# Two-layer block: RWKV recurrence, attention, pooling and feed-forward networks

A Trainium2 kernel in raw Bass, and a series of changes to it. Each change is traced through the code, then its result is given.

The kernel runs a two-layer block over 512 tokens of width 1024, with an RWKV-style recurrence and attention in the first layer, pooling and attention in the second, and a feed-forward network after each. Most weights arrive in units of 2048 columns in `raw`; the Pool engine splits each into `Wh` and `Wl`, and `mm3` forms a product from three matmuls on the high and low parts. PE works on bank pairs of one PSUM tensor `ps`, which ACT and DVE evacuate into SBUF buffers that the phases overlay by address. Dependencies between engines are hand-written semaphore counts, such as `pair_full` against `pair_taken` for a bank pair, and `Order` makes an engine wait for its own instruction. The recurrence runs in `Fori(0, 4)` loops on PE, ACT and DVE with two head pairs per trip, and the feed-forward sums collect in `Y`.

## The inputs

The reference program's inputs, by name, type and shape:

~~~text
x: float32 [1, 512, 1024]
rel_bias: float32 [32, 12]
norm_mix_pre: float32 [1, 1024]
norm_mix_post: float32 [1, 1024]
norm_ffn_pre: float32 [1, 1024]
norm_ffn_post: float32 [1, 1024]
w_in: float32 [1, 1024, 7680]
b_gate: float32 [1, 2048]
shift_mu: float32 [1, 3328]
w0: float32 [1, 1024]
w_w2: float32 [1, 64, 1024]
a0: float32 [1, 1024]
w_a2: float32 [1, 64, 1024]
w_g2: float32 [1, 128, 1024]
k_k: float32 [1, 1024]
k_a: float32 [1, 1024]
r_k: float32 [1, 16, 64]
ln_x_w: float32 [1, 1024]
ln_x_b: float32 [1, 1024]
w_att_branch: float32 [1, 256, 1024]
w_rwkv_branch: float32 [1, 1024, 1024]
w_out: float32 [1, 1024, 1024]
w_ffn1: float32 [1, 1024, 4096]
w_ffn2: float32 [1, 4096, 1024]
norm_mix_2: float32 [1, 1024]
w_in_2: float32 [1, 1024, 3328]
w_pool_group_2: float32 [1, 4, 128, 128]
pool_scale_2: float32 [1, 512]
sink_2: float32 [1, 8]
w_pool_branch_2: float32 [1, 512, 1024]
w_attn_branch_2: float32 [1, 512, 1024]
w_out_2: float32 [1, 1024, 1024]
norm_ffn_2: float32 [1, 1024]
w_ffn_gate_2: float32 [1, 1024, 2816]
w_ffn_up_2: float32 [1, 1024, 2816]
w_ffn_down_2: float32 [1, 2816, 1024]
norm_final_2: float32 [1024]
~~~

## The kernel

This version passes the check below. Parts that the changes do not touch are left out, as marked.

~~~python
import math
from contextlib import ExitStack
import numpy as np
import concourse.bass as bass
from concourse import mybir
F32 = mybir.dt.float32
F32R = mybir.dt.float32r
I32 = mybir.dt.int32
ACT = mybir.ActivationFunctionType
ALU = mybir.AluOpType
AX = mybir.AxisListType
P = 128
T = 512
NT = T // P
D = 1024
KT = D // P
HD = 64
UNIT = 2048
NEG = -1e30
KAPPA = math.exp(-0.5)
EPS = 1e-6
LN_EPS = 64e-5
L2_EPS2 = 1e-24
ATT_W = 768
N_GROUPS = 3
DILATIONS = (1, 4, 16)
KEYS = 128
N_BUCKETS = 32
MAX_DIST = KEYS * DILATIONS[-1]
RW = 1024
PAIRS = 8
FF1_GROUPS = 16
D_FF2 = 2816
FF2_GROUPS = D_FF2 // 256
POOL_W = 512
Q_HEADS2 = 8
LEVELS = (2, 4, 8, 16, 32, 64, 128)
DVE_STEPS = 52
STAGES = [("qk", 6), ("v", 3), ("lora", 1), ("rwkv", 16), ("gate0", 4), ("attb", 1), ("rwkvb", 4),
          ("wout", 4), ("ffn", 2 * FF1_GROUPS), ("pool", 2), ("q2", 2), ("kv2", 1), ("group", 1),
          ("gatep", 4), ("gatea", 4), ("poolb", 2), ("attnb", 2), ("wout2", 4), ("ffn2", 3 * FF2_GROUPS)]
USES = dict(qk=6, v=3, lora=1, gate0=4, attb=4, rwkv=16, rwkvb=4, wout=4, ffn=FF1_GROUPS, pool=2, q2=2,
            kv2=1, gatep=4, gatea=4, group=2, poolb=4, attnb=4, wout2=4, ffn2=2 * FF2_GROUPS)
UNIT0, USE0 = {}, {}
# ... lines 45 to 49 left out
N_UNITS = _n
PCOLS = [("mu", 26), ("w0", 8), ("a0", 8), ("k_k", 8), ("k_a", 8), ("r_k", 8), ("ln_w", 8), ("ln_b", 8),
         ("b_gate", 16), ("mix_pre", 8), ("ffn_pre", 8), ("mix2", 8), ("ffn2", 8), ("pool_scale", 4)]
PC = {}
# ... lines 54 to 57 left out
N_PCOLS = _c
CCOLS = [("ident", P), ("ones_head", P), ("ones", P), ("strict_incl", 2 * P), ("levels", len(LEVELS) * P),
         ("absdist", 3 * P), ("eps", 1), ("ln_eps", 1)]
CC = {}
# ... lines 62 to 65 left out
N_CCOLS = _c
TOE_LEN = 640
# ... lines 68 to 71 left out
    def put(name, a):
        tab[:, CC[name]:CC[name] + a.shape[1]] = a
# ... lines 74 to 101 left out
def inv_counts():
    t = np.arange(T)
    rows = []
    for w in (2, 4, 8, 16):
        n = np.clip(t + w // 2, 0, T) - np.clip(t - w // 2, 0, T)
        rows.append(1.0 / n.astype(np.float32))
    return np.stack(rows).astype(np.float32)
def build(nc, x, wpack, lora_wa, lora_g, params, rel_bias, post_gains, sink, ctab, btab, icount, out):
    toe_dram = nc.dram_tensor("bias_rows_dram", (4, N_GROUPS, TOE_LEN), F32, kind="Internal").ap()
    SKEW = P * (TOE_LEN + 1)
    toe_skew = nc.dram_tensor("bias_skewed_dram", (12, SKEW), F32, kind="Internal").ap()
    with ExitStack() as ctx:
        top = [nc.sbuf_base + (-nc.sbuf_base) % 64]
        def place(name, shape, dt=F32, at=None):
            size = 4 * int(np.prod(shape[1:]))
            if at is None:
                at = top[0]
                top[0] += size + (-size) % 64
            return nc.alloc_sbuf_tensor_at(name, shape, dt, offset=at), at + size + (-size) % 64
        def fixed(name, shape, dt=F32):
            return place(name, shape, dt)[0]
        class Region:
            def __init__(self, at):
                self.at = at
            def __call__(self, name, shape, dt=F32):
                t, self.at = place(name, shape, dt, self.at)
                assert self.at <= nc.sbuf_usable_end, (name, self.at - nc.sbuf_usable_end)
                return t
        def sem(name):
            return ctx.enter_context(nc.semaphore(name))
        Xr = fixed("x_res", [P, NT, D])
        x_at = top[0] - 4 * NT * D
        Y = fixed("y_tok", [P, NT, D])
# ... lines 135 to 140 left out
        C = fixed("consts", [P, N_CCOLS])
        PR = fixed("params_sb", [P, N_PCOLS])
        stat = fixed("stat", [P, 64])
        OAT = fixed("att_out", [P, 2, T])
        FWA = fixed("lora_in", [P, 2, T])
        base = top[0]
        r = Region(base)
        QK = r("qk_t", [P, 12, T])
        V1 = r("v_tok", [P, NT, ATT_W])
        TOE = r("toe", [P, 12, T])
# ... lines 151 to 153 left out
        RB = r("rel_bias_sb", [N_BUCKETS + 1, 12])
        BT = r("buckets_sb", [N_BUCKETS + 1, N_GROUPS * TOE_LEN])
        RROW = r("bias_rows", [4, N_GROUPS, TOE_LEN])
        r = Region(base + 4 * (12 * T + NT * ATT_W + 12 * T))
        LRAW = r("lora_raw", [P, 2, T + 1])
        LTMP = r("lora_tmp", [P, 2, T])
        ORW = place("rwkv_out", [P, PAIRS, T], at=x_at)[0]
        G1 = place("gate1", [P, KT, T], at=y_at)[0]
        r = Region(base)
        LWA = r("lora_wa_sb", [P, 2 * P])
        LGW = r("lora_g_sb", [P, 2 * P])
        RAW = r("rkv", [P, 3, 2, T + 1])
        SZ = r("sig_w", [P, T])
        Ab = r("iclr", [P, T])
        Gb = r("rwkv_gate", [P, T])
        CS = r("cum_decay", [P, T])
        KK = r("kk", [P, T])
        E = r("work_e", [P, T])
        T1 = r("work_t", [P, T])
        X2 = r("work_x", [P, T])
        RA = r("ra", [P, NT, 2, P])
        KB = r("kb", [P, 2, T])
        TV = r("v_chunk", [P, NT, P])
        TK = r("k_chunk", [P, NT, P])
        TB = r("b_chunk", [P, NT, P])
        GM = [r(f"gram{h}", [P, NT, 4, P]) for h in range(2)]
# ... lines 180 to 182 left out
        TT = [r(f"tinv_t{h}", [P, NT, P]) for h in range(2)]
        S = r("state", [P, HD])
        RH = r("rhs_sb", [P, P])
        SA = r("sa_sb", [P, P])
        LM = r("mid_decay", [P, 2, NT])
        K16 = 4 * KT * T
        MG = place("merged", [P, KT, T], at=base)[0]
# ... lines 190 to 193 left out
        GN = place("gains", [P, D], at=base + 4 * K16)[0]
        JUNK = place("squares", [P, D], at=base + 4 * K16 + K16 // 4)[0]
# ... lines 196 to 198 left out
        HR = r("hid_raw", [P, 2, T])
# ... lines 200 to 203 left out
        KD = r("k2_t", [P, 2, T])
# ... lines 205 to 213 left out
        SNK = r("sink_sb", [P, Q_HEADS2])
        PW = r("pool_tmp", [P, 2, T + 32])
        IC = place("icount_sb", [P, 4, T], at=y_at)[0]
# ... lines 217 to 220 left out
        ps = ctx.enter_context(nc.psum_tensor("ps", [P, 8, 512], F32))
# ... lines 222 to 244 left out
        gate_ready, merged_hi, merged_lo, split_hi, split_lo, x_ready, yrms_ready = (
            sem(n) for n in ("gate_ready", "merged_hi", "merged_lo", "split_hi", "split_lo", "x_ready", "yrms_ready"))
        hid_raw, hid_sq, hid_hi, hid_lo = (sem(n) for n in ("hid_raw", "hid_sq", "hid_hi", "hid_lo"))
        y_ready, z_ready, pd_ready, kraw_ready = (sem(n) for n in ("y_ready", "z_ready", "pd_ready", "kraw_ready"))
        lora_w_in = sem("lora_w_in")
        pair_open = sem("pair_open")
        rs = {n: sem(n) for n in ("z_full", "sig_ready", "z_read", "sq_ready", "ss_full", "nrm_ready", "sqrt_ready",
                                  "rk_ready", "bonus_full", "csm_ready", "exps_ready", "rakb_ready",
                                  "tok_full", "tok_ready", "gram_full", "gram_taken", "m_ready", "x_full",
                                  "x1_ready", "tt_full", "t_ready", "t2_ready", "s_ready", "rhs_full", "rhs_ready",
                                  "sa_full", "sa_ready", "s_full", "y_full", "yraw_ready", "mu_full",
                                  "ysq_ready", "var_full", "std_ready", "tt_last")}
        dve_rwkv = sem("dve_rwkv_order")
        class Order:
            def __init__(self, eng, s, base=0):
                self.eng, self.sem, self.base, self.n = eng, s, base, 0
            def __call__(self, ins):
                ins.then_inc(self.sem, 1)
                self.n += 1
                self.eng.wait_ge(self.sem, self.n + self.base)
        def f32(ap):
            return ap.bitcast(F32)
        def bank(b, n=512):
            return ps[:, b, 0:n]
        def pcol(name, k=0):
            c = PC[name] + k
            return PR[:, c:c + 1]
        def pcol_dyn(name, k):
            return PR[:, bass.ds(k + PC[name], 1)]
# ... lines 274 to 336 left out
        def _(sp):
            def load(n, slot):
                sp.dma_start(raw[:, slot, :], wpack[bass.ds(n, 1)].rearrange("a p f -> p (a f)")
                             if not isinstance(n, int) else wpack[n]).then_inc(unit_in[slot], 16)
            sp.dma_start(Xr[:], x.rearrange("(t p) d -> p t d", p=P)).then_inc(x_in, 16)
            sp.dma_start(C[:], ctab).then_inc(consts_in, 16)
# ... lines 343 to 352 left out
        def _(pool):
            for n in range(N_UNITS):
                slot = n % 2
                pool.wait_ge(unit_in[slot], 16 * (n // 2 + 1))
                if n >= 2:
                    pool.wait_ge(*read_by[n - 2])
                nc.gpsimd.tensor_copy(Wh[:, slot, :], raw[:, slot, :]).then_inc(hi_ready, 1)
                pool.wait_ge(hi_ready, n + 1)
                nc.gpsimd.tensor_tensor(Wl[:, slot, :], raw[:, slot, :], f32(Wh[:, slot, :]),
                                        ALU.subtract).then_inc(lo_ready, 1)
        @block.tensor
        def _(pe):
            mm = nc.tensor.matmul
            def mm3(dst, wh, wl, ah, al, first, last):
                mm(dst, wh, ah, start=first, stop=False)
                mm(dst, wh, al, start=False, stop=False)
                return mm(dst, wl, ah, start=False, stop=last)
            def wait_pair(name, i, per, j, d):
                par = d % 2
                if isinstance(i, int):
                    if d + per * i >= 2:
                        pe.wait_ge(pair_taken[par], (d + per * i) // 2)
                else:
                    pe.wait_ge(pair_taken[par], i * (per // 2) + d // 2)
# ... lines 377 to 393 left out
            def rows_of(slot, kts, k, c0, n):
                a = k * (UNIT // kts) + c0
                return Wh[:, slot, a:a + n], Wl[:, slot, a:a + n]
            def transposes(k):
                pe.wait_ge(xn_ready, NT * (k + 1))
                for kt in range(KT):
                    if k or kt >= 4:
                        pe.wait_ge(ht_lo, KT * k + kt - 3)
                    for tt in range(NT):
                        last = nc.tensor.transpose(ps[:, 4 + kt % 4, tt * P:(tt + 1) * P],
                                                   Y[:, tt, kt * P:(kt + 1) * P], ident)
                    last.then_inc(ht_full, 1)
            def attention(a):
                items, first, LG, PT = a["items"], a["first"], a["LG"], a["PT"]
                def logits(i):
                    if first + i:
                        pe.wait_ge(lg_read, first + i)
                    for s in items[i]["segs"]:
                        last = mm(bank(s["bank"], s["n"]), s["q"], s["k"], start=True, stop=True)
                    last.then_inc(lg_full, 1)
# ... lines 414 to 496 left out
            for par in range(2):
                pe.wait_ge(pair_taken[par], (USE0["rwkv"] + 1 - par) // 2)
            pe.wait_ge(toe_in, 16)
            attention(att[0])
            pe.wait_ge(o_taken, len(items1))
            with pe.Fori(0, 4) as q:
                for j in range(4):
                    unit_cm("rwkv", q, 4, j)
                for pp in range(2):
                    def w(name, m, k, pp=pp):
                        pe.wait_ge(rs[name], q * (2 * m) + (m * pp + k))
                    def inc(ins, name):
                        ins.then_inc(rs[name], 1)
                    pe.wait_ge(lora_w_in, q * 32 + 32)
                    pe.wait_ge(lora_act, 3)
                    pe.wait_ge(pair_open, q * 2 + (pp + 1))
                    cols = slice(pp * P, (pp + 1) * P)
                    mm(bank(4), LWA[0:HD, cols], FWA[0:HD, 0, :], start=True, stop=True)
# ... lines 515 to 562 left out
                    for t in range(NT):
                        tok = slice(t * P, (t + 1) * P)
                        if t:
                            w("s_ready", NT, t + 1)
                        for h in range(2):
                            rows, hc = slice(HD * h, HD * h + HD), slice(HD * h, HD * h + HD)
                            mm(bank(4 + h, HD), RA[rows, t, 1, :], S[rows, :], start=True, stop=False)
                            last = mm(bank(4 + h, HD), GM[h][:, t, 1, :], TV[:, t, hc], start=False, stop=True)
                        inc(last, "rhs_full")
                        w("rhs_ready", NT, t + 1)
                        for h in range(2):
                            hc = slice(HD * h, HD * h + HD)
                            last = mm(ps[:, 4, P + HD * h:P + HD * h + HD], TT[h][:, t, :], RH[:, hc], start=True, stop=True)
                        inc(last, "sa_full")
                        for h in range(2):
                            rows, hc = slice(HD * h, HD * h + HD), slice(HD * h, HD * h + HD)
                            mm(ps[rows, 6, tok], S[rows, :], RA[rows, t, 0, :], start=True, stop=False)
                            mm(ps[rows, 6, tok], TV[:, t, hc], GM[h][:, t, 0, :], start=False, stop=False)
                        w("sa_ready", NT, t + 1)
                        if t < NT - 1:
                            for h in range(2):
                                rows, hc = slice(HD * h, HD * h + HD), slice(HD * h, HD * h + HD)
                                mm(ps[rows, 5, P:P + HD], TB[:, t, hc], SA[:, hc], start=True, stop=False)
                                last = mm(ps[rows, 5, P:P + HD], TK[:, t, hc], TV[:, t, hc], start=False, stop=True)
                            inc(last, "s_full")
                        for h in range(2):
                            rows, hc = slice(HD * h, HD * h + HD), slice(HD * h, HD * h + HD)
                            last = mm(ps[rows, 6, tok], SA[:, hc], GM[h][:, t, 2, :], start=False, stop=True)
                    inc(last, "y_full")
                    w("yraw_ready", 1, 1)
# ... lines 593 to 610 left out
            unit_cm("ffn", 0, 0, 0)
            def up1(i, per, j, k):
                n = n0 + k
                pe.wait_ge(lo_ready, i * 4 + (n + 1))
                d = USE0["ffn"] + j
                wait_pair("ffn", i, 2, 0, d)
                for c in range(2):
                    for kt in range(KT):
                        wh, wl = rows_of(n % 2, KT, kt, c * P, P)
                        last = mm3(bank(2 * (d % 2) + c), wh, wl, HTh[:, kt, :], HTl[:, kt, :], kt == 0, kt == KT - 1)
                last.then_inc(pair_full, 1)
            def ffn1_step(i, rows):
                up1(i, 2, 1, 1)
                down(n0 + 2, i * 4 + (n0 + 3), 0, rows(0), i * 2 + 1)
                up1(i, 2, 2, 3)
                down(n0 + 4, i * 4 + (n0 + 5), 1, rows(1), i * 2 + 2)
# ... lines 627 to 662 left out
            for par in range(2):
                pe.wait_ge(pair_taken[par], (USE0["gatep"] + 1 - par) // 2)
            pe.wait_ge(kd_in, 32)
            attention(att[1])
# ... lines 667 to 682 left out
            def up2(i, j, k):
                for v in range(2):
                    n = m0 + k + v
                    pe.wait_ge(lo_ready, i * 6 + (n + 1))
                    d = USE0["ffn2"] + 2 * j + v
                    wait_pair("ffn2", i, 4, 0, d)
                    for c in range(2):
                        for kt in range(KT):
                            wh, wl = rows_of(n % 2, KT, kt, c * P, P)
                            last = mm3(bank(2 * (d % 2) + c), wh, wl, HTh[:, kt, :], HTl[:, kt, :],
                                       kt == 0, kt == KT - 1)
                    last.then_inc(pair_full, 1)
# ... lines 695 to 703 left out
        def _(act):
            order = Order(act, act_order)
            actf = nc.scalar.activation
            def square_sums(src, k, ready, count):
                for tt in range(NT):
                    order(actf(JUNK[:], src[:, tt, :], ACT.Square, accum_out=stat[:, tt:tt + 1]))
                actf(stat[:, 4:8], stat[:, 0:4], ACT.Sqrt, scale=1.0 / D,
                     bias=C[:, CC["eps"]:CC["eps"] + 1]).then_inc(ready, 1)
            def split_transposed(k, gain):
                for kt in range(KT):
                    act.wait_ge(ht_full, KT * k + kt + 1)
                    actf(HTh[:, kt, :], bank(4 + kt % 4), ACT.Copy, scale=pcol(gain, kt)).then_inc(ht_hi, 1)
            def evac_cols(name, i, per, j, dst, func=ACT.Copy, bias=None, scale=1.0, dst_per=2):
                d = USE0[name] + j
                act.wait_ge(pair_full, i * per + (d + 1))
                b = 2 * (d % 2)
                if bias is None:
                    last = actf(dst, ps[:, b:b + 2, :], func, scale=scale)
                else:
                    for c in range(2):
                        last = actf(dst[:, c, :], bank(b + c), func, bias=bias(c))
                last.then_inc(pair_taken[d % 2], 1)
            def attention(a):
                items, first, LG, PT = a["items"], a["first"], a["LG"], a["PT"]
                for i, it in enumerate(items):
# ... lines 729 to 733 left out
                    actf(LG[:, i % 2, 0:it["n"]], LG[:, i % 2, 0:it["n"]], ACT.Exp, bias=stat[:, st + 1:st + 2],
                         accum_out=stat[:, st + 2:st + 3]).then_inc(exp_ready, 1)
                    for c, (v0, nv) in enumerate(it["chunks"]):
                        g = it["chunk0"] + c
                        act.wait_ge(pt_full, g + 1)
                        if c == 0 and first + i:
                            act.wait_ge(pv_full, first + i)
                        actf(PT[:, v0:v0 + nv, :].rearrange("p a b -> p (a b)"), bank(7 - 4 * (g % 2), nv * P),
                             ACT.Copy).then_inc(pt_taken, 1)
                    act.wait_ge(pv_full, first + i + 1)
                    actf(it["out"], ps[it["rows"], 2, 0:P], ACT.Copy).then_inc(o_taken, 1)
            act.wait_ge(rows_full, 1)
            order(actf(RROW[:, :, 0:T], ps[0:4, 4:7, :], ACT.Copy))
            actf(RROW[:, :, T:TOE_LEN], ps[0:4, 7, 0:3 * P].rearrange("h (g c) -> h g c", g=3),
                 ACT.Copy).then_inc(rows_ready, 1)
            act.wait_ge(rows_ready, 1)
            act.dma_start(toe_dram, RROW[:]).then_inc(toe_stored, 16)
            act.wait_ge(toe_stored, 16)
# ... lines 752 to 763 left out
            with act.Fori(1, 3) as i:
                evac_cols("qk", i, 2, 0, QK[:, bass.ds(i * 4, 2), :])
                evac_cols("qk", i, 2, 1, QK[:, bass.ds(i * 4 + 2, 2), :])
            for u in range(3):
                d = USE0["v"] + u
                act.wait_ge(pair_full, d + 1)
                actf(V1[:, :, 256 * u:256 * u + 256],
                     ps[:, 2 * (d % 2):2 * (d % 2) + 2, :].rearrange("p a (b c) -> p (a b) c", b=2),
                     ACT.Copy).then_inc(pair_taken[d % 2], 1)
            d = USE0["lora"]
            act.wait_ge(pair_full, d + 1)
            actf(LRAW[:, :, 1:T + 1], ps[:, 2 * (d % 2):2 * (d % 2) + 2, :], ACT.Copy
                 ).then_inc(pair_taken[d % 2], 1)
            act.wait_ge(lora_shifted, 1)
            actf(FWA[0:HD, 0, :], LTMP[0:HD, 0, :], ACT.Tanh).then_inc(lora_act, 1)
            actf(FWA[HD:P, 0, :], LTMP[HD:P, 0, :], ACT.Copy).then_inc(lora_act, 1)
            actf(FWA[:, 1, :], LTMP[:, 1, :], ACT.Sigmoid).then_inc(lora_act, 1)
            attention(att[0])
            with act.Fori(0, 4) as q:
                act.wait_ge(pair_open, q * 2 + 1)
                act.dma_start(LWA[:], lora_wa[:, bass.ds(q * 256, 256)]).then_inc(lora_w_in, 16)
                act.dma_start(LGW[:], lora_g[:, bass.ds(q * 256, 256)]).then_inc(lora_w_in, 16)
                for j in range(3):
                    d = USE0["rwkv"] + j
                    act.wait_ge(pair_full, q * 4 + (d + 1))
                    actf(RAW[:, j, :, 1:T + 1], ps[:, 2 * (d % 2):2 * (d % 2) + 2, :], ACT.Copy
                         ).then_inc(pair_taken[d % 2], 1)
                d = USE0["rwkv"]
                act.wait_ge(pair_full, q * 4 + (d + 4))
                b = 2 * ((d + 3) % 2)
                for c in range(2):
                    last = actf(G1[:, bass.ds(q * 2 + c, 1), :].rearrange("p a t -> p (a t)"), bank(b + c),
                                ACT.Sigmoid, bias=pcol_dyn("b_gate", q * 2 + (KT + c)))
                last.then_inc(pair_taken[(d + 3) % 2], 1)
                for pp in range(2):
                    def w(name, m, k, pp=pp):
                        act.wait_ge(rs[name], q * (2 * m) + (m * pp + k))
                    def inc(ins, name):
                        ins.then_inc(rs[name], 1)
# ... lines 803 to 821 left out
                            if lv == nl - 1:
                                inc(last, "tt_last")
                            else:
                                inc(actf(Tb[h][:].rearrange("p a b -> p (a b)"), bank(4 + h), ACT.Copy), "t_ready")
                    for t in range(NT):
                        w("rhs_full", NT, t + 1)
                        inc(actf(RH[:].rearrange("p (h c) -> p h c", h=2), ps[:, 4:6, 0:HD], ACT.Copy), "rhs_ready")
                    w("y_full", 1, 1)
                    inc(actf(E[:], bank(6), ACT.Copy), "yraw_ready")
                    w("var_full", 1, 1)
                    inc(actf(X2[:], bank(5), ACT.Sqrt, scale=1.0 / HD, bias=C[:, CC["ln_eps"]:CC["ln_eps"] + 1]),
                        "std_ready")
            act.wait_ge(pair_open, PAIRS + 1)
            actf(OAh[:], OAT[:], ACT.Copy).then_inc(split_hi, 1)
            actf(ORh[:], ORW[:], ACT.Copy).then_inc(split_hi, 1)
            for u in range(4):
                evac_cols("gate0", 0, 0, u, MG[:, 2 * u:2 * u + 2, :], ACT.Sigmoid,
                          bias=lambda c, u=u: pcol("b_gate", 2 * u + c))
            act.dma_start(GN[:], post_gains[0]).then_inc(gain_in, 16)
            act.wait_ge(split_lo, 2)
            act.dma_start(Xr[:], x.rearrange("(t p) d -> p t d", p=P)).then_inc(x_back, 16)
            def merged_and_out(k, name, M):
                act.wait_ge(merged_hi, 2 * k + 1)
                actf(HTh[:], M[:], ACT.Copy).then_inc(merged_hi, 1)
                for u in range(4):
                    d = USE0[name] + u
                    act.wait_ge(pair_full, d + 1)
                    tt = 2 * (u % 2)
                    actf(Y[:, tt:tt + 2, 512 * (u // 2):512 * (u // 2) + 512], ps[:, 2 * (d % 2):2 * (d % 2) + 2, :],
                         ACT.Copy).then_inc(pair_taken[d % 2], 1)
            merged_and_out(0, "wout", MG)
            for d in (USE0["wout"] + 2, USE0["wout"] + 3):
                act.wait_ge(pair_taken[d % 2], d // 2 + 1)
            square_sums(Y, 0, yrms_ready, 1)
            act.wait_ge(x_ready, 1)
            square_sums(Xr, 1, rms_ready, 2)
            act.dma_start(GN[:], post_gains[1]).then_inc(gain_in, 16)
            split_transposed(1, "ffn_pre")
            def hidden1(i, j):
                d = USE0["ffn"] + j
                act.wait_ge(pair_full, i * 2 + (d + 1))
                b = 2 * (d % 2)
                if not (isinstance(i, int) and i == 0 and j == 0):
                    act.wait_ge(hid_sq, i * 2 + j)
                actf(HR[:], ps[:, b:b + 2, :], ACT.Relu).then_inc(pair_taken[d % 2], 1)
                act.wait_ge(hid_sq, i * 2 + (j + 1))
                if not (isinstance(i, int) and i == 0):
                    act.wait_ge(row_full, i * (2 * NT) + (NT * (j - 1)))
                actf(HIh[:, j % 2, :, :], HR2[:], ACT.Copy).then_inc(hid_hi, 1)
            hidden1(0, 0)
            hidden1(0, 1)
            with act.Fori(1, FF1_GROUPS // 2) as i:
                hidden1(i, 0)
                hidden1(i, 1)
            act.wait_ge(row_taken, NT * FF1_GROUPS)
            square_sums(Y, 0, yrms_ready, 2)
            act.wait_ge(x_ready, 2)
            square_sums(Xr, 2, rms_ready, 3)
            split_transposed(2, "mix2")
            act.dma_start(SNK[:], sink).then_inc(sink_in, 16)
            act.dma_start(IC[:].rearrange("p w t -> p (w t)"), icount).then_inc(ic_in, 16)
            act.wait_ge(kraw_ready, 1)
            for u in range(2):
                evac_cols("pool", 0, 0, u, Zp[:, 2 * u:2 * u + 2, 16:16 + T])
            for u in range(2):
# ... lines 887 to 893 left out
            act.dma_start(KD[0:HD, 1, :], KD[HD:P, 1, :]).then_inc(kd_in, 16)
            actf(V2[:].rearrange("p a b -> p (a b)"), bank(b + 1), ACT.Copy).then_inc(pair_taken[d % 2], 1)
            for u in range(2):
                d = USE0["group"] + u
# ... lines 898 to 906 left out
            for u in range(4):
                evac_cols("gatea", 0, 0, u, G2[:, 2 * u:2 * u + 2, :], ACT.Sigmoid)
            actf(O2h[:], O2[:], ACT.Copy).then_inc(split_hi, 1)
            merged_and_out(1, "wout2", MG2)
            act.wait_ge(x_ready, 3)
            square_sums(Xr, 3, rms_ready, 4)
            act.dma_start(GN[:], post_gains[2]).then_inc(gain_in, 16)
            split_transposed(3, "ffn2")
            def hidden2(i, j):
                d = USE0["ffn2"] + 2 * j
                act.wait_ge(pair_full, i * 4 + (d + 1))
                b = 2 * (d % 2)
                act.wait_ge(hid_sq, i * 2 + (FF1_GROUPS + j))
                actf(HR[:], ps[:, b:b + 2, :], ACT.Sigmoid).then_inc(hid_raw, 1)
                act.wait_ge(hid_sq, i * 2 + (FF1_GROUPS + j + 1))
                act.wait_ge(row_full, i * (2 * NT) + (NT * (FF1_GROUPS + j - 2) + NT))
                actf(HIh[:, j % 2, :, :], HR2[:], ACT.Copy).then_inc(hid_hi, 1)
            with act.Fori(0, FF2_GROUPS // 2) as i:
                hidden2(i, 0)
# ... lines 926 to 933 left out
        def _(dve):
            order = Order(dve, dve_order)
            v = nc.vector
            def used(d):
                dve.wait_ge(pair_taken[d % 2], d // 2 + 1)
            def normalise(k):
                dve.wait_ge(rms_ready, k + 1)
                order(v.reciprocal(stat[:, 8:12], stat[:, 4:8]))
                for tt in range(NT):
                    v.tensor_scalar(Y[:, tt, :], Xr[:, tt, :], stat[:, 8 + tt:9 + tt], None,
                                    ALU.mult).then_inc(xn_ready, 1)
            def split_transposed(k, gain):
                for kt in range(KT):
                    dve.wait_ge(ht_hi, KT * k + kt + 1)
                    v.scalar_tensor_tensor(HTl[:, kt, :], bank(4 + kt % 4), pcol(gain, kt), f32(HTh[:, kt, :]),
                                           ALU.mult, ALU.subtract).then_inc(ht_lo, 1)
            def add_normed(k):
                dve.wait_ge(yrms_ready, k + 1)
                dve.wait_ge(gain_in, 16 * (k + 1))
                order(v.reciprocal(stat[:, 8:12], stat[:, 4:8]))
                for tt in range(NT):
                    order(v.scalar_tensor_tensor(Y[:, tt, :], Y[:, tt, :], stat[:, 8 + tt:9 + tt], GN[:],
                                                 ALU.mult, ALU.mult))
                v.tensor_tensor(Xr[:], Xr[:], Y[:], ALU.add).then_inc(x_ready, 1)
                dve.wait_ge(x_ready, [1, 2][k])
            def attention(a):
# ... lines 960 to 1007 left out
            def cast4(ap):
                return ap.unsqueeze(1).to_broadcast([P, NT, P])
            with dve.Fori(0, 4) as q:
                o = Order(dve, dve_rwkv, q * DVE_STEPS)
                for j in (1, 2):
                    d = USE0["rwkv"] + j
                    dve.wait_ge(pair_taken[d % 2], q * 2 + (d // 2 + 1))
                for pp in range(2):
                    def w(name, m, k, pp=pp):
                        dve.wait_ge(rs[name], q * (2 * m) + (m * pp + k))
                    def inc(ins, name):
                        ins.then_inc(rs[name], 1)
                    rr, kk_, vv = (RAW[:, j, pp, 1:T + 1] for j in range(3))
                    pcol_p = lambda name, k=0, pp=pp: pcol_dyn(name, q * 2 + (pp + k))
                    dve.wait_ge(pair_open, q * 2 + (pp + 1))
                    for j, f in enumerate((rr, kk_, vv)):
                        o(v.tensor_tensor(T1[:], RAW[:, j, pp, 0:T], f, ALU.subtract))
                        o(v.scalar_tensor_tensor(f, T1[:], pcol_p("mu", 8 * j), f, ALU.mult, ALU.add))
                    o(v.tensor_scalar(KK[:], kk_, pcol_p("k_k"), None, ALU.mult))
                    inc(v.tensor_tensor(X2[:], KK[:], KK[:], ALU.mult), "sq_ready")
                    w("z_read", 1, 1)
# ... lines 1029 to 1045 left out
                    inc(v.tensor_tensor(T1[:], E[:], SZ[:], ALU.subtract), "csm_ready")
                    dve.wait_ge(rs["csm_ready"], q * 2 + (pp + 1))
                    o(v.tensor_tensor(SZ[:], bank(4), vv, ALU.mult))
                    w("exps_ready", 1, 1)
# ... lines 1050 to 1052 left out
                    v.tensor_tensor(KB[:, 0, :], kk_, X2[:], ALU.mult)
                    inc(v.tensor_tensor(KB[:, 1, :], Ab[:], X2[:], ALU.mult), "rakb_ready")
                    o(v.tensor_tensor(LM[:, 1, 0:NT - 1], as4(E[:])[:, 0:NT - 1, P - 1], LM[:, 0, 1:NT], ALU.mult))
                    inc(v.memset(S[:], 0.0), "s_ready")
                    for t in range(NT):
                        w("gram_full", NT, t + 1)
                        v.memset(stat[:, 40 + t:41 + t], 0.0)
                        for h in range(2):
                            ins = v.copy_predicated(GM[h][:, t, :, :].rearrange("p (a b) c -> p a (b c)", a=2),
                                                    mask.unsqueeze(1).to_broadcast([P, 2, 2 * P]),
                                                    ps[:, 4 + 2 * (t % 2) + h, :].rearrange("p (a b) -> p a b", a=2))
                        inc(ins, "gram_taken")
                    w("gram_taken", NT, NT)
# ... lines 1066 to 1078 left out
                            w("x_full", 2 * nl, 2 * lv + h + 1)
                            inc(v.tensor_tensor(Xb[h][:], b3(4 + h), cast4(ident), ALU.add), "x1_ready")
                            if lv + 1 < nl:
                                inc(v.tensor_tensor(Mb[h][:], GM[h][:, :, 3, :], lmask(lv + 1), ALU.mult), "m_ready")
                    for t in range(NT):
                        w("sa_full", NT, t + 1)
                        inc(v.tensor_copy(SA[:], ps[:, 4, P:2 * P]), "sa_ready")
                        if t < NT - 1:
                            w("s_full", NT - 1, t + 1)
                            o(v.tensor_tensor(S[:], ps[:, 5, P:P + HD], S[:], ALU.add))
                            inc(v.tensor_scalar(S[:], S[:], LM[:, 1, t:t + 1], None, ALU.mult), "s_ready")
                    w("mu_full", 1, 1)
                    o(v.scalar_tensor_tensor(T1[:], bank(4), -1.0 / HD, E[:], ALU.mult, ALU.add))
                    inc(v.tensor_tensor(X2[:], T1[:], T1[:], ALU.mult), "ysq_ready")
                    w("std_ready", 1, 1)
                    o(v.reciprocal(X2[:], X2[:]))
# ... lines 1095 to 1097 left out
                    v.tensor_tensor(ORW[:, bass.ds(q * 2 + pp, 1), :].rearrange("p a t -> p (a t)"), T1[:], Gb[:],
                                    ALU.mult).then_inc(pair_open, 1)
                assert o.n == DVE_STEPS, o.n
            dve.wait_ge(pair_open, PAIRS + 1)
            dve.wait_ge(split_hi, 1)
            v.tensor_tensor(OAl[:], OAT[:], f32(OAh[:]), ALU.subtract).then_inc(split_lo, 1)
            dve.wait_ge(split_hi, 2)
            v.tensor_tensor(ORl[:], ORW[:], f32(ORh[:]), ALU.subtract).then_inc(split_lo, 1)
            def gate_times(name, uses, M, G=None, tmp=None):
                for u in range(uses):
# ... lines 1108 to 1111 left out
                    if G is None:
                        v.tensor_tensor(m, m, src, ALU.mult).then_inc(pair_taken[d % 2], 1)
                        dve.wait_ge(pair_taken[d % 2], d // 2 + 1)
                    else:
                        g = G[:, 2 * u:2 * u + 2, :]
                        v.tensor_tensor(g, g, src, ALU.mult).then_inc(pair_taken[d % 2], 1)
                        dve.wait_ge(pair_taken[d % 2], d // 2 + 1)
                        order(v.tensor_tensor(m, m, g, ALU.add))
            def merge_low(k, M):
                dve.sem_inc(merged_hi, 1)
                dve.wait_ge(merged_hi, 2 * k + 2)
                v.tensor_tensor(HTl[:], M[:], f32(HTh[:]), ALU.subtract).then_inc(merged_lo, 1)
# ... lines 1124 to 1128 left out
            dve.wait_ge(x_back, 16)
            add_normed(0)
            normalise(1)
            split_transposed(1, "ffn_pre")
            order(v.memset(Y[:], 0.0))
            def add_rows(i, j, rows0):
                if rows0 or not (isinstance(i, int) and 2 * i + j == 0):
                    dve.wait_ge(row_taken, i * (2 * NT) + (rows0 + NT * j))
                for tt in range(NT):
                    dve.wait_ge(row_full, i * (2 * NT) + (rows0 + NT * j + tt + 1))
                    b = 4 + 2 * (tt % 2)
                    v.tensor_tensor(Y[:, tt, :].rearrange("p (a b) -> p a b", a=2), ps[:, b:b + 2, :],
                                    Y[:, tt, :].rearrange("p (a b) -> p a b", a=2), ALU.add).then_inc(row_taken, 1)
            def hidden1(i, j):
                d = USE0["ffn"] + j
                dve.wait_ge(pair_taken[d % 2], i + (d // 2 + 1))
                if not (isinstance(i, int) and 2 * i + j == 0):
                    dve.wait_ge(hid_lo, i * 2 + j)
                v.tensor_tensor(HR2[:], HR[:], HR[:], ALU.mult).then_inc(hid_sq, 1)
                dve.wait_ge(hid_hi, i * 2 + (j + 1))
                v.tensor_tensor(HIl[:, j % 2, :, :], HR2[:], f32(HIh[:, j % 2, :, :]), ALU.subtract).then_inc(hid_lo, 1)
            hidden1(0, 0)
            hidden1(0, 1)
            add_rows(0, 0, 0)
# ... lines 1153 to 1181 left out
            for u in range(2):
                d = USE0["group"] + u
                dve.wait_ge(split_hi, 3 + u)
                for c in range(2):
                    g = 2 * u + c
                    last = v.scalar_tensor_tensor(YPl[:, g, :], bank(2 * (d % 2) + c), pcol("pool_scale", g),
                                                  f32(YPh[:, g, :]), ALU.mult, ALU.subtract)
                last.then_inc(pair_taken[d % 2], 1)
            dve.wait_ge(sink_in, 16)
            attention(att[1])
# ... lines 1192 to 1198 left out
            for d in (USE0["wout2"] + 2, USE0["wout2"] + 3):
                used(d)
            v.tensor_tensor(Xr[:], Xr[:], Y[:], ALU.add).then_inc(x_ready, 1)
            dve.wait_ge(x_ready, 3)
            normalise(3)
            split_transposed(3, "ffn2")
            order(v.memset(Y[:], 0.0))
            R0 = NT * FF1_GROUPS
            def hidden2(i, j):
                d = USE0["ffn2"] + 2 * j
                dve.wait_ge(hid_raw, i * 2 + (j + 1))
                dve.wait_ge(hid_lo, i * 2 + (FF1_GROUPS + j))
                b = 2 * (d % 2)
                v.tensor_tensor(HR2[:], ps[:, b:b + 2, :], HR[:], ALU.mult).then_inc(pair_taken[d % 2], 1)
                dve.wait_ge(pair_taken[d % 2], i * 2 + (d // 2 + 1))
                d += 1
                dve.wait_ge(pair_full, i * 4 + (d + 1))
                b = 2 * (d % 2)
                v.tensor_tensor(HR2[:], ps[:, b:b + 2, :], HR2[:], ALU.mult).then_inc(pair_taken[d % 2], 1)
                dve.wait_ge(pair_taken[d % 2], i * 2 + (d // 2 + 1))
                dve.sem_inc(hid_sq, 1)
                dve.wait_ge(hid_hi, i * 2 + (FF1_GROUPS + j + 1))
                v.tensor_tensor(HIl[:, j % 2, :, :], HR2[:], f32(HIh[:, j % 2, :, :]), ALU.subtract).then_inc(hid_lo, 1)
            hidden2(0, 0)
            hidden2(0, 1)
# ... lines 1224 to 1232 left out
            add_rows(i, 0, R0)
            dve.wait_ge(row_taken, NT * (FF1_GROUPS + FF2_GROUPS))
            v.tensor_tensor(Xr[:], Xr[:], Y[:], ALU.add).then_inc(x_ready, 1)
            dve.wait_ge(rms_ready, 5)
            dve.wait_ge(gain_in, 48)
            order(v.reciprocal(stat[:, 8:12], stat[:, 4:8]))
            for tt in range(NT):
# ... lines 1240 to 1242 left out
def kernel(**inputs):
# ... lines 1244 to 1247 left out
    def unit(w, kts):
        u = np.ascontiguousarray(w.reshape(kts, P, -1).transpose(1, 0, 2)).reshape(P, -1)
        return u if u.shape[1] == UNIT else np.concatenate([u, np.zeros((P, UNIT - u.shape[1]), u.dtype)], 1)
    def cols(w, c0, n, step=256, kts=KT):
        return [unit(w[:, c:c + step], kts) for c in range(c0, c0 + n, step)]
    def grid(w):
        return [unit(w[r:r + 512, c:c + 512], 4) for c in (0, 512) for r in (0, 512)]
    def ffn(ups, down, groups):
        out = []
        for g in range(groups + 1):
            if g < groups:
                out += [unit(u[:, 256 * g:256 * g + 256], KT) for u in ups]
            if g > 0:
                out.append(unit(down[256 * (g - 1):256 * g], 2))
        return out
# ... lines 1263 to 1297 left out
    for name, arr in arrays.items():
        arr = np.ascontiguousarray(arr)
        feeds[f"in_{name}"] = arr
        args.append(nc.dram_tensor(f"in_{name}", arr.shape, mybir.dt.from_np(arr.dtype), kind="ExternalInput").ap())
    args.append(nc.dram_tensor("out_x", (T, D), F32, kind="ExternalOutput").ap())
# ... lines 1303 to 1306 left out
~~~

## The check

Each version is built for the chip and then run in the instruction-level simulator with its race detector on. The run must end, and the outputs must be finite and agree with the reference within bounds. A version can fail by a data race (a PSUM bank conflict among them), a semaphore race, a deadlock, NaN or inf, wrong values, a read of memory that it has not written, or a refusal by the build. The simulator fills memory that was never written with NaN and refuses most reads of bytes that still belong to an earlier tile.

## Change 1, to the kernel above

~~~diff
--- before.py
+++ after.py
@@ -713,9 +713,13 @@
                 for kt in range(KT):
                     act.wait_ge(ht_full, KT * k + kt + 1)
                     actf(HTh[:, kt, :], bank(4 + kt % 4), ACT.Copy, scale=pcol(gain, kt)).then_inc(ht_hi, 1)
+            def hi(n, i=0, per=0):
+                act.wait_ge(unit_in[n % 2], i * (8 * per) + 16 * (n // 2 + 1))
+                actf(Wh[:, n % 2, :], raw[:, n % 2, :], ACT.Copy).then_inc(hi_ready, 1)
             def evac_cols(name, i, per, j, dst, func=ACT.Copy, bias=None, scale=1.0, dst_per=2):
                 d = USE0[name] + j
                 act.wait_ge(pair_full, i * per + (d + 1))
+                hi(UNIT0[name] + j + 2, i, per)
                 b = 2 * (d % 2)
                 if bias is None:
                     last = actf(dst, ps[:, b:b + 2, :], func, scale=scale)
@@ -742,6 +746,8 @@
                              ACT.Copy).then_inc(pt_taken, 1)
                     act.wait_ge(pv_full, first + i + 1)
                     actf(it["out"], ps[it["rows"], 2, 0:P], ACT.Copy).then_inc(o_taken, 1)
+            hi(0)
+            hi(1)
             act.wait_ge(rows_full, 1)
             order(actf(RROW[:, :, 0:T], ps[0:4, 4:7, :], ACT.Copy))
             actf(RROW[:, :, T:TOE_LEN], ps[0:4, 7, 0:3 * P].rearrange("h (g c) -> h g c", g=3),
@@ -767,6 +773,7 @@
             for u in range(3):
                 d = USE0["v"] + u
                 act.wait_ge(pair_full, d + 1)
+                hi(UNIT0["v"] + u + 2)
                 actf(V1[:, :, 256 * u:256 * u + 256],
                      ps[:, 2 * (d % 2):2 * (d % 2) + 2, :].rearrange("p a (b c) -> p (a b) c", b=2),
                      ACT.Copy).then_inc(pair_taken[d % 2], 1)
~~~

The change adds an ACT helper `hi` that copies `raw` into `Wh` and increments `hi_ready`, called at the start and during some evacuations, while the Pool loop stays as it is. Two things are to be checked: whether the writes of each `Wh` slot by ACT and Pool are ordered against each other, and whether Pool's wait for `hi_ready` at `n + 1` still means that unit `n` is in `Wh`.

At `n = 0` Pool takes `slot` 0, waits for `unit_in[0]` at 16, and writes `Wh[:, 0, :]` with its `tensor_copy`; its `read_by` wait applies only from `n >= 2`. ACT's first call, `hi(0)`, evaluates its own wait to the same `unit_in[0]` at 16 and writes the same `Wh[:, 0, :]`. One DMA completion releases both engines, and neither waits for the other before its copy. The two writes cover the same 2048 columns with no order between them, which is a data race at the very first unit.

`hi_ready` now receives two increments for unit 0, one from each engine. Pool's `pool.wait_ge(hi_ready, n + 1)` asks for 1, which ACT's copy alone supplies while Pool's own copy is unfinished, so the subtraction into `Wl` can read `Wh` under a write. `hi(1)` takes ACT's share to 2, and the wait for unit 1 loses its meaning as well. This second fault is met later, because that wait follows the doubled write.

Verdict: it fails with a data race.

Result: the version failed with a data race.

~~~text
RaceCondition: Single-core race (core 0)
WRITE(w_hi_54) without proper synchronization with prior op WRITE(w_hi_54) which is Activation instruction #1, but this WRITE is only synchronized with Activation instructions through #0.
Prior Instruction I-6244 : ACT Activation wait:S[unit_in_even]>=16 out=[dt.float32r@w_hi_54_set:[[4096, 128], [1, 2048]]] in=[dt.float32@w_raw_53_set:[[4096, 128], [1, 2048]], 0, 1, 0] func=ActivationFunctionType.Copy  update:S[hi_ready]++1
Current Instruction I-170 :  PL TensorCopy wait:S[unit_in_even]>=16 out=[dt.float32r@w_hi_54_set:[[4096, 128], [1, 2048]]] in=[dt.float32@w_raw_53_set:[[4096, 128], [1, 2048]]]  update:S[hi_ready]++1
~~~

## Change 2, to the kernel above

~~~diff
--- before.py
+++ after.py
@@ -1132,8 +1132,6 @@
             split_transposed(1, "ffn_pre")
             order(v.memset(Y[:], 0.0))
             def add_rows(i, j, rows0):
-                if rows0 or not (isinstance(i, int) and 2 * i + j == 0):
-                    dve.wait_ge(row_taken, i * (2 * NT) + (rows0 + NT * j))
                 for tt in range(NT):
                     dve.wait_ge(row_full, i * (2 * NT) + (rows0 + NT * j + tt + 1))
                     b = 4 + 2 * (tt % 2)
~~~

The change removes the `row_taken` wait at the head of `add_rows`, leaving the `row_full` wait before each addition into `Y`. Two things are to be checked: whether each `row_full` wait implies, through the PE's own waits on `row_taken`, that the previous addition into the same `Y[:, tt, :]` has completed, and whether the first additions of each FFN are ordered after the memset of `Y`.

Number the rows r = 4g + `tt` through both networks; `Y[:, tt, :]` takes rows four apart, while `b = 4 + 2 * (tt % 2)` gives rows two apart the same banks. An addition's one signal is `row_taken`. Inside a group DVE runs only these additions, so in the race-free kernel above PE can refill banks for row 4g+2 only after `row_taken` reaches 4g+1, and for row 4g+3 after 4g+2. The removed wait stood at the group's head and took no part in this. Those counts include every earlier addition, rows 4g-2 and 4g-1 among them. Rows 4g-4 and 4g-3 were covered by the previous group's last two refills, since PE runs matmuls in program order. Each `row_full` wait therefore implies the addition four rows back.

`order(v.memset(Y[:], 0.0))` increments `dve_order` and makes DVE wait for it, ahead of the additions of either network. `Y`'s later readers keep `act.wait_ge(row_taken, NT * FF1_GROUPS)`, at 64, and DVE's wait for 108.

Verdict: it passes the check.

Result: the version passed the check.

## Change 3, on top of change 2

~~~diff
--- before.py
+++ after.py
@@ -566,13 +566,13 @@
                             w("s_ready", NT, t + 1)
                         for h in range(2):
                             rows, hc = slice(HD * h, HD * h + HD), slice(HD * h, HD * h + HD)
-                            mm(bank(4 + h, HD), RA[rows, t, 1, :], S[rows, :], start=True, stop=False)
-                            last = mm(bank(4 + h, HD), GM[h][:, t, 1, :], TV[:, t, hc], start=False, stop=True)
+                            mm(ps[:, 4, hc], RA[rows, t, 1, :], S[rows, :], start=True, stop=False)
+                            last = mm(ps[:, 4, hc], GM[h][:, t, 1, :], TV[:, t, hc], start=False, stop=True)
                         inc(last, "rhs_full")
                         w("rhs_ready", NT, t + 1)
                         for h in range(2):
                             hc = slice(HD * h, HD * h + HD)
-                            last = mm(ps[:, 4, P + HD * h:P + HD * h + HD], TT[h][:, t, :], RH[:, hc], start=True, stop=True)
+                            last = mm(ps[:, 5, hc], TT[h][:, t, :], RH[:, hc], start=True, stop=True)
                         inc(last, "sa_full")
                         for h in range(2):
                             rows, hc = slice(HD * h, HD * h + HD), slice(HD * h, HD * h + HD)
@@ -582,8 +582,8 @@
                         if t < NT - 1:
                             for h in range(2):
                                 rows, hc = slice(HD * h, HD * h + HD), slice(HD * h, HD * h + HD)
-                                mm(ps[rows, 5, P:P + HD], TB[:, t, hc], SA[:, hc], start=True, stop=False)
-                                last = mm(ps[rows, 5, P:P + HD], TK[:, t, hc], TV[:, t, hc], start=False, stop=True)
+                                mm(ps[rows, 7, 0:HD], TB[:, t, hc], SA[:, hc], start=True, stop=False)
+                                last = mm(ps[rows, 7, 0:HD], TK[:, t, hc], TV[:, t, hc], start=False, stop=True)
                             inc(last, "s_full")
                         for h in range(2):
                             rows, hc = slice(HD * h, HD * h + HD), slice(HD * h, HD * h + HD)
@@ -825,7 +825,7 @@
                                 inc(actf(Tb[h][:].rearrange("p a b -> p (a b)"), bank(4 + h), ACT.Copy), "t_ready")
                     for t in range(NT):
                         w("rhs_full", NT, t + 1)
-                        inc(actf(RH[:].rearrange("p (h c) -> p h c", h=2), ps[:, 4:6, 0:HD], ACT.Copy), "rhs_ready")
+                        inc(actf(RH[:], bank(4, P), ACT.Copy), "rhs_ready")
                     w("y_full", 1, 1)
                     inc(actf(E[:], bank(6), ACT.Copy), "yraw_ready")
                     w("var_full", 1, 1)
@@ -850,8 +850,6 @@
                     actf(Y[:, tt:tt + 2, 512 * (u // 2):512 * (u // 2) + 512], ps[:, 2 * (d % 2):2 * (d % 2) + 2, :],
                          ACT.Copy).then_inc(pair_taken[d % 2], 1)
             merged_and_out(0, "wout", MG)
-            for d in (USE0["wout"] + 2, USE0["wout"] + 3):
-                act.wait_ge(pair_taken[d % 2], d // 2 + 1)
             square_sums(Y, 0, yrms_ready, 1)
             act.wait_ge(x_ready, 1)
             square_sums(Xr, 1, rms_ready, 2)
@@ -877,6 +875,7 @@
             square_sums(Y, 0, yrms_ready, 2)
             act.wait_ge(x_ready, 2)
             square_sums(Xr, 2, rms_ready, 3)
+            act.dma_start(GN[:], post_gains[2]).then_inc(gain_in, 16)
             split_transposed(2, "mix2")
             act.dma_start(SNK[:], sink).then_inc(sink_in, 16)
             act.dma_start(IC[:].rearrange("p w t -> p (w t)"), icount).then_inc(ic_in, 16)
@@ -910,7 +909,6 @@
             merged_and_out(1, "wout2", MG2)
             act.wait_ge(x_ready, 3)
             square_sums(Xr, 3, rms_ready, 4)
-            act.dma_start(GN[:], post_gains[2]).then_inc(gain_in, 16)
             split_transposed(3, "ffn2")
             def hidden2(i, j):
                 d = USE0["ffn2"] + 2 * j
@@ -1019,7 +1017,6 @@
                         ins.then_inc(rs[name], 1)
                     rr, kk_, vv = (RAW[:, j, pp, 1:T + 1] for j in range(3))
                     pcol_p = lambda name, k=0, pp=pp: pcol_dyn(name, q * 2 + (pp + k))
-                    dve.wait_ge(pair_open, q * 2 + (pp + 1))
                     for j, f in enumerate((rr, kk_, vv)):
                         o(v.tensor_tensor(T1[:], RAW[:, j, pp, 0:T], f, ALU.subtract))
                         o(v.scalar_tensor_tensor(f, T1[:], pcol_p("mu", 8 * j), f, ALU.mult, ALU.add))
@@ -1056,7 +1053,7 @@
                     inc(v.memset(S[:], 0.0), "s_ready")
                     for t in range(NT):
                         w("gram_full", NT, t + 1)
-                        v.memset(stat[:, 40 + t:41 + t], 0.0)
+                        v.memset(stat[:, 40:41], 0.0)
                         for h in range(2):
                             ins = v.copy_predicated(GM[h][:, t, :, :].rearrange("p (a b) c -> p a (b c)", a=2),
                                                     mask.unsqueeze(1).to_broadcast([P, 2, 2 * P]),
@@ -1082,10 +1079,10 @@
                                 inc(v.tensor_tensor(Mb[h][:], GM[h][:, :, 3, :], lmask(lv + 1), ALU.mult), "m_ready")
                     for t in range(NT):
                         w("sa_full", NT, t + 1)
-                        inc(v.tensor_copy(SA[:], ps[:, 4, P:2 * P]), "sa_ready")
+                        inc(v.tensor_copy(SA[:], bank(5, P)), "sa_ready")
                         if t < NT - 1:
                             w("s_full", NT - 1, t + 1)
-                            o(v.tensor_tensor(S[:], ps[:, 5, P:P + HD], S[:], ALU.add))
+                            o(v.tensor_tensor(S[:], ps[:, 7, 0:HD], S[:], ALU.add))
                             inc(v.tensor_scalar(S[:], S[:], LM[:, 1, t:t + 1], None, ALU.mult), "s_ready")
                     w("mu_full", 1, 1)
                     o(v.scalar_tensor_tensor(T1[:], bank(4), -1.0 / HD, E[:], ALU.mult, ALU.add))
@@ -1140,8 +1137,6 @@
             def hidden1(i, j):
                 d = USE0["ffn"] + j
                 dve.wait_ge(pair_taken[d % 2], i + (d // 2 + 1))
-                if not (isinstance(i, int) and 2 * i + j == 0):
-                    dve.wait_ge(hid_lo, i * 2 + j)
                 v.tensor_tensor(HR2[:], HR[:], HR[:], ALU.mult).then_inc(hid_sq, 1)
                 dve.wait_ge(hid_hi, i * 2 + (j + 1))
                 v.tensor_tensor(HIl[:, j % 2, :, :], HR2[:], f32(HIh[:, j % 2, :, :]), ALU.subtract).then_inc(hid_lo, 1)
@@ -1205,7 +1200,6 @@
             def hidden2(i, j):
                 d = USE0["ffn2"] + 2 * j
                 dve.wait_ge(hid_raw, i * 2 + (j + 1))
-                dve.wait_ge(hid_lo, i * 2 + (FF1_GROUPS + j))
                 b = 2 * (d % 2)
                 v.tensor_tensor(HR2[:], ps[:, b:b + 2, :], HR[:], ALU.mult).then_inc(pair_taken[d % 2], 1)
                 dve.wait_ge(pair_taken[d % 2], i * 2 + (d // 2 + 1))
~~~

The change moves the recurrence's `rhs`, `sa` and state products to banks 4, 5 and 7, loads the last `GN` row earlier, reuses one `stat` column and drops several same-engine waits. Two things are to be checked: whether `square_sums(Y, 0, yrms_ready, 1)` reads `Y` only after the last `wout` evacuations have completed, and whether each relocated product's `start=True` spares results still needed in its bank.

In `merged_and_out(0, "wout", MG)` the evacuation u = 2 writes `Y[:, 0:2, 512:1024]`. The first `Square` reads `Y[:, 0, :]`, and with both `pair_taken` waits gone nothing awaits that write. This is a fault, but `wout` runs after the whole rwkv loop. In that loop h = 0's group in bank 4 or 5 is finished when h = 1's `start=True` arrives, and the Trainium skill's "PSUM — Partial Sum Buffer" says that only bits are cleared. Bank 7 separates the heads by quadrants, and the open sums sit in bank 6. Each relocated `start=True` spares the results still needed in its bank.

The memset in the gram loop went from `stat[:, 40 + t:41 + t]`, four columns, to `stat[:, 40:41]`, one, and it carries no increment. Between t = 0 and t = 1 DVE waits only for PE's `gram_full`. The products of t = 1 land in banks 6 and 7, those of t = 0 in 4 and 5, so their arrival says nothing of the memset at t = 0; `w("gram_taken", NT, NT)` follows the loop. Two writes of one column race in the first pair. Both store 0.0, so a chip would keep the same value.

Verdict: it fails with a data race.

Result: the version failed with a data race.

~~~text
RaceCondition: Single-core race (core 0)
WRITE(stat_58) without proper synchronization with prior op WRITE(stat_58) which is DVE instruction #162, but this WRITE is only synchronized with DVE instructions through #160.
Prior Instruction I-7725 : DVE Memset wait:S[gram_full]>=R[DVE_tmp_7722] out=[dt.float32@stat_58_set+40:[[64, 128], [1, 1]]] mode=Const constant=0 
Current Instruction I-7731 : DVE Memset wait:S[gram_full]>=R[DVE_tmp_7728] out=[dt.float32@stat_58_set+40:[[64, 128], [1, 1]]] mode=Const constant=0 
~~~
